# A change to a kernel

A Trainium2 kernel in raw Bass for eight cores. Each change is traced through the code before it is run; then its result is given, and at the end why.

## The inputs

From the reference program:

~~~python
D_MODEL = 1024
BATCH = 16
SEQ = 2048
DEPTH = 2
ATT_WIDTH = D_MODEL // 2
HEAD_DIM = 128
ATT_HEADS = ATT_WIDTH // HEAD_DIM
ROT_DIM = HEAD_DIM // 4
ROPE_THETA = 500000.0
MOBA_BLOCK = 256
MOBA_TOPK = 3
Q_CHUNK = 128
POOL_WIDTH = D_MODEL // 2
POOL_WINDOWS = (2, 4, 8, 16)
POOL_GROUPS = len(POOL_WINDOWS)
POOL_GROUP_W = POOL_WIDTH // POOL_GROUPS
EVEN_IN = 4 * ATT_WIDTH + 2 * POOL_WIDTH
S5_WIDTH = D_MODEL // 2
S5_GROUP_IN = 16
S5_GROUPS = S5_WIDTH // S5_GROUP_IN
S5_STATE = 64
CONV_WIDTH = D_MODEL // 2
CONV_K = 31
ODD_IN = 2 * S5_WIDTH + 3 * CONV_WIDTH
N_EVEN = (DEPTH + 1) // 2
N_ODD = DEPTH // 2
EPS = 1e-6
NEG = -1e30
def setup_inputs(seed: int = 0) -> dict:
    key = jax.random.key(seed)
    ks = jax.random.split(key, 24)
    nrm = jax.random.normal
    f32 = jnp.float32
    D = D_MODEL
    x = nrm(ks[0], (BATCH, SEQ, D), f32)
    pre_norm_g = 1.0 + 0.05 * nrm(ks[1], (DEPTH, D), f32)
    post_norm_g = 1.0 + 0.05 * nrm(ks[2], (DEPTH, D), f32)
    e_w_in = nrm(ks[3], (N_EVEN, D, EVEN_IN), f32) * D ** -0.5
    e_pool_w = nrm(ks[4], (N_EVEN, POOL_GROUPS, POOL_GROUP_W, POOL_GROUP_W), f32) * POOL_GROUP_W ** -0.5
    e_pool_scale = 1.0 + 0.05 * nrm(ks[5], (N_EVEN, POOL_WIDTH), f32)
    e_w_out = nrm(ks[6], (N_EVEN, ATT_WIDTH + POOL_WIDTH, D), f32) * (ATT_WIDTH + POOL_WIDTH) ** -0.5
    o_w_in = nrm(ks[7], (N_ODD, D, ODD_IN), f32) * D ** -0.5
    n_idx = jnp.arange(S5_STATE, dtype=f32)
    o_lam_re = -0.5 + 0.01 * nrm(ks[8], (N_ODD, S5_GROUPS, S5_STATE), f32)
    o_lam_im = math.pi * n_idx[None, None, :] + 0.01 * nrm(ks[9], (N_ODD, S5_GROUPS, S5_STATE), f32)
    o_log_dt = jax.random.uniform(ks[10], (N_ODD, S5_GROUPS), f32, math.log(1e-3), math.log(1e-1))
    o_b_re = nrm(ks[11], (N_ODD, S5_GROUPS, S5_STATE, S5_GROUP_IN), f32) * (2.0 * S5_GROUP_IN) ** -0.5
    o_b_im = nrm(ks[12], (N_ODD, S5_GROUPS, S5_STATE, S5_GROUP_IN), f32) * (2.0 * S5_GROUP_IN) ** -0.5
    o_c_re = nrm(ks[13], (N_ODD, S5_GROUPS, S5_GROUP_IN, S5_STATE), f32) * (2.0 * S5_STATE) ** -0.5
    o_c_im = nrm(ks[14], (N_ODD, S5_GROUPS, S5_GROUP_IN, S5_STATE), f32) * (2.0 * S5_STATE) ** -0.5
    o_d = nrm(ks[15], (N_ODD, S5_WIDTH), f32)
    o_glu_w = nrm(ks[16], (N_ODD, S5_WIDTH, 2 * S5_WIDTH), f32) * S5_WIDTH ** -0.5
    o_glu_b = 0.01 * nrm(ks[17], (N_ODD, 2 * S5_WIDTH), f32)
    o_dw = nrm(ks[18], (N_ODD, CONV_K, CONV_WIDTH), f32) * CONV_K ** -0.5
    o_ln_g = 1.0 + 0.05 * nrm(ks[19], (N_ODD, CONV_WIDTH), f32)
    o_ln_b = 0.01 * nrm(ks[20], (N_ODD, CONV_WIDTH), f32)
    o_pw = nrm(ks[21], (N_ODD, CONV_WIDTH, CONV_WIDTH), f32) * CONV_WIDTH ** -0.5
    o_w_out = nrm(ks[22], (N_ODD, S5_WIDTH + CONV_WIDTH, D), f32) * (S5_WIDTH + CONV_WIDTH) ** -0.5
    return {"x": x, "pre_norm_g": pre_norm_g, "post_norm_g": post_norm_g,
            "e_w_in": e_w_in, "e_pool_w": e_pool_w, "e_pool_scale": e_pool_scale, "e_w_out": e_w_out,
            "o_w_in": o_w_in, "o_lam_re": o_lam_re, "o_lam_im": o_lam_im, "o_log_dt": o_log_dt,
            "o_b_re": o_b_re, "o_b_im": o_b_im, "o_c_re": o_c_re, "o_c_im": o_c_im, "o_d": o_d,
            "o_glu_w": o_glu_w, "o_glu_b": o_glu_b, "o_dw": o_dw, "o_ln_g": o_ln_g, "o_ln_b": o_ln_b,
            "o_pw": o_pw, "o_w_out": o_w_out}
~~~

## The kernel

This version passes the check below. Parts that the changes do not touch are left out, as marked.

~~~python
import math
from contextlib import ExitStack
import numpy as np
import concourse.bass as bass
import concourse.mybir as mybir
from concourse.bass_utils import run_bass_kernel_spmd
F32 = mybir.dt.float32
BF16 = mybir.dt.bfloat16
I32 = mybir.dt.int32
ALU = mybir.AluOpType
AF = mybir.ActivationFunctionType
AX = mybir.AxisListType
D = 1024
SEQ = 2048
NB = 2
HD = 128
EPS = 1e-6
# ... lines 18 to 53 left out
    rc = np.zeros((128, 4, 16), np.float32)
# ... lines 55 to 69 left out
        cols = (n + 1) // 2 if half else n
# ... lines 71 to 78 left out
    def bf(self, name, *shape):
        return self.f(name, *shape, half=True)
def build():
# ... lines 82 to 87 left out
    post_g = dr("post_norm_g", [2, D])
# ... lines 89 to 92 left out
    o_w_in = dr("o_w_in", [D, 2560])
# ... lines 94 to 110 left out
    cw_d = dr("cw_scratch", [32, 128, 640], "Internal", BF16)
    cd = {k: dr("c_" + k, list(s)) for k, s in CONST_SHAPES.items()}
    with ExitStack() as top:
        uid = [0]
        def sbt(es, name, shape, dt):
            uid[0] += 1
            return es.enter_context(nc.sbuf_tensor(f"{name}_{uid[0]}", list(shape), dt))
        def sem(name):
            return top.enter_context(nc.semaphore(name))
        psd = [top.enter_context(nc.psum_tensor(f"psd{i}", [128, 1024], F32)) for i in range(3)]
        psf = [psd[i // 2][:, (i % 2) * 512:(i % 2 + 1) * 512] for i in range(6)]
        psf.append(top.enter_context(nc.psum_tensor("psf6", [128, 512], F32)))
        psb = top.enter_context(nc.psum_tensor("psb", [128, 1024], BF16))
        hT = sbt(top, "hT", [128, 8, SEQ], BF16)
        wr = [sbt(top, f"wr{i}", [128, 8, 512], BF16) for i in range(3)]
        xb = sbt(top, "xb", [128, 2, D], F32)
        hb2 = sbt(top, "hb", [128, 2 * D], BF16)
        hb = [hb2[:, 0:D], hb2[:, D:2 * D]]
        gt = sbt(top, "gt", [128, D], F32)
        nst = sbt(top, "nst", [128, 64], F32)
# ... lines 131 to 134 left out
        gbT = sbt(top, "gbT", [128, 4, SEQ], BF16)
        Y = sbt(top, "Y", [128, 4096], F32)
# ... lines 137 to 146 left out
        hn = [q16[:, i * 1024:(i + 1) * 1024] for i in range(4)]
# ... lines 148 to 157 left out
        s_const = sem("const")
        nx_ld = [sem(f"nx_ld{i}") for i in range(6)]
        n_g, n_sq, n_rt, n_rc, n_hb, n_tr, n_ht = [sem("n_" + k) for k in ("g", "sq", "rt", "rc", "hb", "tr", "ht")]
        i_c, i_rs, i_cp, i_ms, i_mm, i_act, i_dve, i_rot, i_r2, i_rp, i_qk, i_lv, i_halo, i_pmm, i_gb, i_ch = [
            sem("i_" + k) for k in ("c", "rs", "cp", "ms", "mm", "act", "dve", "rot", "r2", "rp", "qk", "lv", "halo", "pmm", "gb", "ch")]
        w_ld = [sem(f"w_ld{i}") for i in range(3)]
        a_cp, a_sq, a_nm, a_km, a_kx, a_kb, a_st, a_gt, a_sel, a_selT, a_mr, a_mrd = [
            sem("a_" + k) for k in ("cp", "sq", "nm", "km", "kx", "kb", "st", "gt", "sel", "selT", "mr", "mrd")]
        a_s, a_p, a_pv, a_ln, a_ri, a_ot, a_ga = [sem("a_" + k) for k in ("s", "p", "pv", "ln", "ri", "ot", "ga")]
        o_g, o_mm, o_sq, o_ad, o_rt, o_tm, o_x = [sem("o_" + k) for k in ("g", "mm", "sq", "ad", "rt", "tm", "x")]
        o_xr, o_st = [sem(f"o_xr{i}") for i in range(4)], [sem(f"o_st{i}") for i in range(4)]
        p_ld, p_ld1, p_sc, p_dve, p_pool, p_br, p_wc, p_K, p_wv, p_kmm, p_gtr, p_wr, p_cw, p_tabst, p_blst = [
            sem("p_" + k) for k in ("ld", "ld1", "sc", "dve", "pool", "br", "wc", "K", "wv", "kmm", "gtr", "wr", "cw",
                                    "tabst", "blst")]
        p_cwst = [sem(f"p_cwst{i}") for i in range(2)]
        y_ld = [sem(f"y_ld{i}") for i in range(4)]
        y_g, y_sq, y_rt, y_rc, y_hb, y_tr, y_ht = [sem("y_" + k) for k in ("g", "sq", "rt", "rc", "hb", "tr", "ht")]
# ... lines 175 to 200 stand in the diff
            elif name == "pw":
                dst, src = t[:, 0:4, :], o_pw
            elif name in cols:
                dst, src = t[:], o_w_in[:, cols[name] * 512:(cols[name] + 1) * 512]
            else:
                hf = int(name[2])
                dst, src = t[:], o_w_out[:, hf * 512:(hf + 1) * 512]
            e.dma_start(out=dst, in_=src.rearrange("(k p) n -> p k n", p=128)).then_inc(w_ld[j % 3], 16)
        NI = 160
        def l1_stats(e, j, tt):
# ... lines 211 to 216 left out
                e.wait_ge(o_x, 16 + tt + 1)
            if tt >= 4:
                e.wait_ge(y_tr, o - 3)
            src = xn[tt % 4] if j else tm[tt % 4]
            e.activation(out=hn[tt % 4], in_=src, func=AF.Square, accum_out=nst[:, c0:c0 + 1]).then_inc(y_sq, 1)
            e.wait_ge(y_sq, o + 1)
            e.activation(out=nst[:, c0 + 1:c0 + 2], in_=nst[:, c0:c0 + 1], func=AF.Ln, scale=1.0 / D, bias=EPS).then_inc(y_rc, 1)
            e.wait_ge(y_rc, o + 1)
            e.activation(out=nst[:, c0 + 2:c0 + 3], in_=nst[:, c0 + 1:c0 + 2], func=AF.Exp, scale=-0.5).then_inc(y_rt, 1)
        def l1_scale(e, j, tt):
            e.wait_ge(y_rt, 16 * j + tt + 1)
            src = xn[tt % 4] if j else tm[tt % 4]
            e.scalar_tensor_tensor(out=hn[tt % 4], in0=src, scalar=nst[:, 4 * tt + 2:4 * tt + 3], in1=g1[:], op0=ALU.mult, op1=ALU.mult).then_inc(y_hb, 1)
        def l1_turn(e, j, tt):
# ... lines 231 to 235 left out
            for k in range(8):
                ins = e.transpose(out=psb[:, k * 128:(k + 1) * 128], in_=hn[tt % 4][:, k * 128:(k + 1) * 128], identity=identb[:])
            ins.then_inc(y_tr, 1)
        def l1_ht(e, j, tt):
# ... lines 240 to 246 stand in the diff
                w1_ready(e, "su", j)
            e.wait_ge(y_ht, 16 * j + 4 * c + 4)
# ... lines 249 to 258 left out
                ins = e.matmul(bank[:, :], lhsT=w1tile("su", j)[:, k, m * 128:(m + 1) * 128], rhs=hT[:, k, c * 512:(c + 1) * 512], start=(k == 0), stop=(k == 7))
# ... lines 260 to 268 left out
        def su_rest(e, j, tt0):
            for n in range(4, 16):
                if tt0 < 16 and n % 2 == 0:
# ... lines 272 to 282 stand in the diff
                return x_d[r, tt * 128:(tt + 1) * 128, :], out_d[r, tt * 128:(tt + 1) * 128, :]
# ... lines 284 to 322 left out
        def layer0(block):
# ... lines 324 to 367 left out
            wc4 = blq[:, :, 512:1024].rearrange("p a (g r m) -> p a g r m", g=2, r=2)
# ... lines 369 to 374 stand in the diff
            at_act = {s0[q] + (0, 2, 5, 9, 13, 17)[st]: (q, st) for q in range(4) for st in range(6)}
# ... lines 376 to 380 left out
            def w_ready(e, name, b):
                j = 8 * b + W.index(name)
                e.wait_ge(w_ld[j % 3], 16 * (j // 3 + 1))
# ... lines 384 to 388 left out
            def _(e):
                def scale_rows(call, tt):
# ... lines 391 to 396 stand in the diff
                        e.wait_ge(i_rot, 32 * b + q + 1)
# ... lines 398 to 453 left out
                        e.tensor_tensor(out=Mrow[:, 1024 + hf * 512:1536 + hf * 512], in0=psf[hf][:], in1=stab[:, hf * 512:(hf + 1) * 512], op=ALU.subtract).then_inc(a_mrd, 1)
# ... lines 455 to 474 stand in the diff
# ... lines 475 to 477 left out
# ... lines 478 to 488 stand in the diff
                        ins = e.scalar_tensor_tensor(out=mi, in0=src[:, 16:528], scalar=1.0 / w, in1=u[:, 16:528], op0=ALU.mult, op1=ALU.subtract)
                        if c == 0:
                            e.tensor_tensor(out=src[:, 0:16], in0=src[:, 16:32], in1=rcnt[:, g * 16:(g + 1) * 16], op=ALU.mult).then_inc(i_ch, 1)
# ... lines 492 to 658 left out
                def attend(b):
                    for hq in range(16):
# ... lines 661 to 663 left out
# ... lines 664 to 671 stand in the diff
                    else:
# ... lines 673 to 687 stand in the diff
# ... lines 688 to 692 left out
            def _(e):
                e.dma_start(out=identf[:], in_=cd["ident"][:, :]).then_inc(s_const, 16)
                e.dma_start(out=gt[:], in_=pre_g[0:1, :].partition_broadcast(128)).then_inc(n_g, 16)
                def xload(call, tt):
                    i = norm_slot(call, tt)
                    e.dma_start(out=xs[i], in_=x_d[call, tt * 128:(tt + 1) * 128, :]).then_inc(nx_ld[i], 16)
# ... lines 699 to 705 stand in the diff
# ... lines 706 to 755 left out
# ... lines 756 to 762 stand in the diff
                        hf = int(name[2])
                        src = e_w_out[:, hf * 512:(hf + 1) * 512]
                    e.dma_start(out=wr[j % 3][:], in_=src.rearrange("(k p) n -> p k n", p=128)).then_inc(w_ld[j % 3], 16)
# ... lines 766 to 829 left out
            def _(e):
                def tr(call, tt):
                    e.wait_ge(n_hb, 16 * call + tt + 1)
                    if call + tt == 0:
                        e.wait_ge(s_const, 17)
                    if call or tt:
                        e.wait_ge(n_ht, 16 * call + tt)
                    for k in range(8):
                        ins = e.transpose(out=psb[:, k * 128:(k + 1) * 128], in_=hb[tt % 2][:, k * 128:(k + 1) * 128], identity=identb[:])
                    ins.then_inc(n_tr, 1)
                def group(b, n, name, q):
# ... lines 841 to 847 stand in the diff
                        e.wait_ge(i_dve, 32 * b + p - 15)
                    else:
                        e.wait_ge(i_act, 64 * b + 16 + p - 47)
                    w, m, c = wtile(name, b), q // 4, q % 4
                    for k in range(8):
                        if name == "v":
                            ins = e.matmul(psf[4 + n % 3][:], lhsT=hT[:, k, q * 128:(q + 1) * 128], rhs=w[:, k, :], start=(k == 0), stop=(k == 7))
                        else:
                            ins = e.matmul(psf[4 + n % 3][:], lhsT=w[:, k, m * 128:(m + 1) * 128], rhs=hT[:, k, c * 512:(c + 1) * 512],
                                           start=(k == 0), stop=(k == 7))
                    ins.then_inc(i_mm, 1)
                def rot(b, q):
# ... lines 860 to 863 left out
                    elif b:
# ... lines 865 to 871 stand in the diff
                    else:
                        e.wait_ge(i_r2, 32 * (b + 1))
                    e.matmul(psf[2 + q % 2][:], lhsT=poolw[:, g, :], rhs=mt[q % 2], start=True, stop=True).then_inc(i_pmm, 1)
# ... lines 875 to 890 left out
                def choice(b):
                    e.wait_ge(a_sel, 36 * (b + 1))
                    e.wait_ge(a_km, 8 * (b + 1))
                    for i8 in range(8):
# ... lines 895 to 909 stand in the diff
# ... lines 910 to 929 left out
# ... lines 930 to 942 stand in the diff
# ... lines 943 to 971 left out
                def attend(b):
# ... lines 973 to 989 left out
# ... lines 990 to 996 stand in the diff
                        if b == 1:
                            setup_pe(n)
                        qc, h, kt = items[n]
                        hq = 4 * qc + h
                        off = max(0, kt * 128 - qc * 512)
                        last = kt == 4 * qc + 3
# ... lines 1003 to 1012 stand in the diff
# ... lines 1013 to 1035 left out
            def _(e):
                def stats(call, tt):
                    i, o = norm_slot(call, tt), 16 * call + tt
                    e.wait_ge(nx_ld[i], 16 * norm_used(call, tt))
                    if o >= 2:
                        e.wait_ge(n_tr, o - 1)
                    c0 = 4 * tt
                    e.activation(out=hb[tt % 2], in_=xs[i], func=AF.Square, accum_out=nst[:, c0:c0 + 1]).then_inc(n_sq, 1)
                    e.wait_ge(n_sq, o + 1)
# ... lines 1045 to 1053 stand in the diff
                def project(b):
                    if b == 0:
                        stats(0, 0)
                    for q in range(16):
# ... lines 1058 to 1068 stand in the diff
                        bk = group(b, 16 + q)
# ... lines 1070 to 1092 left out
                    for q in range(16):
                        bk = group(b, 64 + 2 * q)
                        if q >= 2:
# ... lines 1096 to 1102 stand in the diff
                        e.wait_ge(p_ld, 16 * 9)
                        e.activation(out=dtv, in_=dtB, func=AF.Exp).then_inc(p_sc, 1)
# ... lines 1105 to 1143 left out
                def attend(b):
                    oi = NI * b
                    def hq_sum(hq):
# ... lines 1147 to 1149 left out
                        e.activation(out=lns, in_=psf[4 + hq % 2][:], func=AF.Ln).then_inc(a_ln, 1)
                        if hq:
# ... lines 1152 to 1173 stand in the diff
                def output(b):
                    for tt in range(16):
                        out_square(e, b, tt)
# ... lines 1177 to 1189 stand in the diff
                    output(b)
        def layer1(block):
# ... lines 1192 to 1194 left out
            r8 = Region(R8)
# ... lines 1196 to 1202 stand in the diff
            sg = [r8.bf("sg", 512), ry.bf("sg", 512)]
            U = q16[:, 0:8192].rearrange("p (g k) -> p g k", g=32)
            c16 = q16[:, 8192:16384].rearrange("p (c t) -> p c t", c=4)
# ... lines 1206 to 1229 left out
            def ring_uses(b, p, n):
                return len(range(p % n, 16, n)) * b + p // n + 1
            @block.sync
            def _(e):
# ... lines 1234 to 1241 left out
                def tbload(b, p):
                    if p >= 4:
                        e.wait_ge(s_x, 32 * b + 2 * (p - 3))
                    elif b:
                        e.wait_ge(s_x, 32 * b)
# ... lines 1247 to 1257 stand in the diff
                    for p in range(3):
                        cwload(b, p)
                def mix(b):
                    blload(b, 0)
                    blload(b, 1)
                    for ct in range(4):
                        e.wait_ge(l_su, 16 * b + 13 + ct)
                        for g8 in range(8):
# ... lines 1266 to 1271 stand in the diff
                            e.wait_ge(l_g, 16 * b + 4 * ct + 4)
                            for g8 in range(8):
                                e.dma_start(out=GU[:, 8 * ct + g8, 4:260], in_=gdT[16 * g8:16 * g8 + 16, ct, :].rearrange("i (s k) -> i s k", s=8)).then_inc(g_in[ct], 16)
                        if s in ys:
# ... lines 1276 to 1282 left out
                            for u in range(2):
                                g8 = 2 * q + u
                                e.dma_start(out=A[16 * g8:16 * g8 + 16, ct, :].rearrange("i (s k) -> i s k", s=8), in_=U[:, 2 * p + u, :]).then_inc(u_out, 16)
# ... lines 1286 to 1293 stand in the diff
                                e.dma_start(out=c16[16 * g8:16 * g8 + 16, ct, :].rearrange("i (s k) -> i s k", s=8), in_=GU[:, 2 * p + u, 4:260]).then_inc(c_out[ct], 16)
                e.wait_ge(a_ga, 32)
                e.wait_ge(a_pv, 2 * NI)
# ... lines 1297 to 1306 stand in the diff
                    if b + 1 < NB:
# ... lines 1308 to 1326 left out
            def _(e):
                def back(b, p):
# ... lines 1329 to 1338 left out
                        e.wait_ge(s_y, 16 * b + p - 1)
# ... lines 1340 to 1347 stand in the diff
                    if b:
                        e.wait_ge(y_hb, 32)
# ... lines 1350 to 1386 left out
                    if b + 1 < NB:
                        loadl1(e, "su", b + 1)
                    for tt in range(16):
# ... lines 1390 to 1397 stand in the diff
                    for k in range(8):
                        ins = e.matmul(bank[:], lhsT=w[:, k, m * 128:(m + 1) * 128], rhs=hT[:, k, c * 512:(c + 1) * 512], start=(k == 0), stop=(k == 7))
                    ins.then_inc(l_mm, 1)
# ... lines 1401 to 1414 stand in the diff
                    q = 2 * (s % 8) + j
# ... lines 1416 to 1429 left out
                    ins.then_inc(s_v, 1)
# ... lines 1431 to 1444 stand in the diff
                    if p >= 2:
# ... lines 1446 to 1455 left out
                def stats(b, c):
                    if c == 0:
                        e.wait_ge(c_sq, 4 * (b + 1))
                        e.wait_ge(s_d, 32 * (b + 1))
                    elif c >= 2:
                        e.wait_ge(c_dv, 8 * b + 2 * (c - 1))
                    for ct in range(4):
                        e.matmul(psf[c % 2][:], lhsT=ones512[:], rhs=c16[:, ct, c * 512:(c + 1) * 512], start=(ct == 0), stop=(ct == 3))
                    for ct in range(4):
                        ins = e.matmul(psf[(4, 2)[c % 2]][:], lhsT=ones512[:], rhs=c2[:, ct, c * 512:(c + 1) * 512], start=(ct == 0), stop=(ct == 3))
                    ins.then_inc(c_ln, 1)
                def pointwise(b, n):
# ... lines 1468 to 1477 stand in the diff
                    c, mt = n // 4, n % 4
# ... lines 1479 to 1532 left out
            def _(e):
# ... lines 1534 to 1561 left out
                for b in range(NB):
                    for s in range(32):
# ... lines 1564 to 1570 left out
# ... lines 1571 to 1582 stand in the diff
                        e.activation(out=sgf[n % 2], in_=psf[5 + n % 2][:], func=AF.Sigmoid, bias=glub[:, 4 + mt:5 + mt]).then_inc(s_sg, 1)
# ... lines 1584 to 1589 left out
                    for tt in range(16):
                        if b + 1 < NB and tt + 1 < 16:
# ... lines 1592 to 1603 stand in the diff
# ... lines 1604 to 1631 left out
                def variance(b, c):
# ... lines 1633 to 1636 left out
                    e.tensor_tensor(out=m2[:, c, :], in0=psf[(4, 2)[c % 2]][:], in1=m2[:, c, :], op=ALU.subtract).then_inc(c_dv, 1)
                def gate(b, n):
# ... lines 1639 to 1645 stand in the diff
                            scan(b, vs.index(s))
# ... lines 1647 to 1653 left out
                    def normalise(n):
                        e.wait_ge(c_lv, 16 * b + n + 1)
                        e.tensor_tensor(out=u1[n % NU], in0=u1[n % NU], in1=m2[:, n // 4, :], op=ALU.mult).then_inc(c_u, 1)
                    for n in range(16):
                        mt = n % 4
                        e.wait_ge(s_sg, 16 * b + n + 1)
                        if n >= 2:
# ... lines 1661 to 1682 stand in the diff
# ... lines 1683 to 1736 left out
~~~

## The check

Each version is built for the chip and then run in the instruction-level simulator with its race detector on. The run must end, and the outputs must be finite and agree with the reference within bounds. A version can fail by a data race, a semaphore race, a deadlock, NaN or inf, wrong values, a read of memory that it has not written, or a refusal by the build. The simulator fills memory that was never written with NaN and refuses most reads of bytes that still belong to an earlier tile. The race detector takes semaphore waits and drains, with what follows from them, as order. Queue order serves between TensorE's matmuls and transposes, except in the row-tile case below; on another engine it does not order a compute instruction's write after an earlier compute instruction's read, whatever the distance. It also counts as data races, when nothing orders them, two engines on one PSUM bank and 32-partition quadrant, reads included; two matmuls from different row tiles of one tiling mode into one bank and quadrant; and two Pool instructions in which different Q7 cores both read or both write the same 16 partitions, the cores being counted from each operand's start partition. A wait on an engine's compute instruction covers its earlier compute instructions. Most reads of SBUF or PSUM bytes last written under another tensor's name are refused, padding included.

## Change 1, to the kernel above

~~~diff
--- before.py
+++ after.py
@@ -175,26 +175,36 @@
         z_g = sem("z_g")
         l_mm, l_su, l_sg, l_g, l_gt = [sem("l_" + k) for k in ("mm", "su", "sg", "g", "gt")]
         u_in, g_in, c_out = [[sem(f"{k}{i}") for i in range(4)] for k in ("u_in", "g_in", "c_out")]
-        bl_ld, tb_ld, cw_ld = [[sem(f"{k}{i}") for i in range(n)] for k, n in (("bl_ld", 5), ("tb_ld", 4), ("cw_ld", 3))]
+        bl_ld, tb_ld, cw_ld = [[sem(f"{k}{i}") for i in range(n)] for k, n in (("bl_ld", 5), ("tb_ld", 4), ("cw_ld", 4))]
         s_ms, s_mg, s_v, s_p, s_r, s_z, s_q, s_x, s_y, s_d, u_out, s_gm, s_sg, s_tg, s_gc = [
             sem("s_" + k) for k in ("ms", "mg", "v", "p", "r", "z", "q", "x", "y", "d", "uo", "gm", "sg", "tg", "gc")]
         c_cv, c_cp, c_sq, c_ln, c_mean, c_dv, c_lv, c_u, c_rs, c_sn, c_pm, c_gd = [
             sem("c_" + k) for k in ("cv", "cp", "sq", "ln", "mean", "dv", "lv", "u", "rs", "sn", "pm", "gd")]
         W = ["v", "q", "k", "ga", "pu", "gb", "wo0", "wo1"]
         W1 = ["su", "cb", "ca", "gc", "gd", "glu", "pw", "wo0", "wo1"]
+        order = [(0, k, b) for b in range(NB) for k in W] + [(1, k, b) for b in range(NB) for k in W1]
+        def loads_to(layer, name, b):
+            j = order.index((layer, name, b))
+            return j, sum(4 if order[i][0] and order[i][1] in ("cb", "ca") else 1 for i in range(j % 3, j, 3))
         def wtile(name, b):
-            return wr[(8 * b + W.index(name)) % 3]
+            return wr[order.index((0, name, b)) % 3]
         def w_ready(e, name, b):
-            j = 8 * b + W.index(name)
-            e.wait_ge(w_ld[j % 3], 16 * (j // 3 + 1))
+            j, n = loads_to(0, name, b)
+            e.wait_ge(w_ld[j % 3], 16 * (n + 1))
         def w1tile(name, b):
-            return wr[(16 + 9 * b + W1.index(name)) % 3]
-        def w1_ready(e, name, b):
-            j = 16 + 9 * b + W1.index(name)
-            e.wait_ge(w_ld[j % 3], 16 * (j // 3 + 1))
+            return wr[order.index((1, name, b)) % 3]
+        def w1_ready(e, name, b, piece=0):
+            j, n = loads_to(1, name, b)
+            e.wait_ge(w_ld[j % 3], 16 * (n + piece + 1))
+        def load_halves(e, b):
+            for m in range(4):
+                for name, col in (("cb", 3), ("ca", 2)):
+                    j = order.index((1, name, b))
+                    e.dma_start(out=wr[j % 3][:, :, m * 128:(m + 1) * 128],
+                                in_=o_w_in[:, col * 512 + m * 128:col * 512 + (m + 1) * 128].rearrange("(k p) n -> p k n", p=128)).then_inc(w_ld[j % 3], 16)
         def loadl1(e, name, b):
-            cols = {"su": 0, "gc": 1, "ca": 2, "cb": 3, "gd": 4}
-            j = 16 + 9 * b + W1.index(name)
+            cols = {"su": 0, "gc": 1, "gd": 4}
+            j = order.index((1, name, b))
             t = wr[j % 3]
             if name == "glu":
                 dst, src = t[:, :, :].rearrange("p k n -> p (k n)").rearrange("p (k n) -> p k n", k=4), o_glu_w
@@ -240,7 +250,7 @@
             e.wait_ge(y_tr, 16 * j + tt + 1)
             if tt == 0:
                 e.wait_ge(*((l_mm, 80) if j else (p_gtr, 8)))
-            e.activation(out=hT[:, :, tt * 128:(tt + 1) * 128], in_=psb[:, :].rearrange("p (k t) -> p k t", k=8), func=AF.Copy).then_inc(y_ht, 1)
+            e.tensor_copy(out=hT[:, :, tt * 128:(tt + 1) * 128], in_=psb[:, :].rearrange("p (k t) -> p k t", k=8)).then_inc(y_ht, 1)
         def su_group(e, j, n):
             c, m = n // 4, n % 4
             if n == 0:
@@ -272,11 +282,8 @@
                     l1_turn(e, j, tt0)
                     tt0 += 1
                 su_group(e, j, n)
-        def su_evict_rest(e, j, tt0):
+        def su_evict_rest(e, j):
             for n in range(4, 16):
-                if tt0 < 16 and n % 2 == 0:
-                    l1_ht(e, j, tt0)
-                    tt0 += 1
                 su_evict(e, j, n)
         def out_rows(r, tt):
             if r < 2:
@@ -369,6 +376,8 @@
             base = Y[:, 3584:4096].rearrange("p (a r k) -> p a r k", a=16, r=2)
             tabq = Y[:, 0:2048].rearrange("p (a r k) -> p a r k", a=4, r=2)
             psbF = psb[:, :].bitcast(F32)
+            pool_at = [(3 - q % 4, q // 4) for q in range(16)]
+            halo = Y[:, 3648:3712].rearrange("p (g t) -> p g t", g=4)
             at = {}
             s0 = (40, 78, 106, 135)
             at_pe = {s0[q] + 3 + 4 * st: (q, st) for q in range(4) for st in range(4)}
@@ -391,6 +400,9 @@
                     i, o = norm_slot(call, tt), 16 * call + tt
                     e.wait_ge(n_rt, o + 1)
                     e.scalar_tensor_tensor(out=hb[tt % 2], in0=xs[i], scalar=nst[:, 4 * tt + 2:4 * tt + 3], in1=gt[:], op0=ALU.mult, op1=ALU.mult).then_inc(n_hb, 1)
+                def turn(call, tt):
+                    e.wait_ge(n_tr, 16 * call + tt + 1)
+                    e.tensor_copy(out=hT[:, :, tt * 128:(tt + 1) * 128], in_=psb[:, :].rearrange("p (k t) -> p k t", k=8)).then_inc(n_ht, 1)
                 def rope(b):
                     def tail(q):
                         c, r = q % 4, q % 2
@@ -455,20 +467,24 @@
                 def pools(b):
                     ch = 44 * b
                     def gate(q):
-                        g, c = q // 4, q % 4
+                        g, c = pool_at[q]
                         e.wait_ge(i_pmm, 16 * b + q + 1)
                         e.wait_ge(i_act, 64 * b + 32 + 2 * q + 2)
                         e.scalar_tensor_tensor(out=gbT[:, g, c * 512:(c + 1) * 512], in0=psf[2 + q % 2][:], scalar=pscale[:, g:g + 1],
                                                in1=gbT[:, g, c * 512:(c + 1) * 512], op0=ALU.mult, op1=ALU.mult).then_inc(i_gb, 1)
                     e.wait_ge(a_mr, b + 1)
-                    e.memset(ub[0][:, 0:16], 0.0).then_inc(i_halo, 1)
                     for q in range(16):
-                        g, c = q // 4, q % 4
+                        g, c = pool_at[q]
                         if q >= 1:
                             gate(q - 1)
-                        u, un, mi, w = ub[q % 2], ub[(q + 1) % 2], mt[q % 2], (2, 4, 8, 16)[g]
+                        u, mi, w = ub[q % 2], mt[q % 2], (2, 4, 8, 16)[g]
+                        if c:
+                            e.wait_ge(i_halo, 32 * b + 2 * q - 6)
+                            e.tensor_copy(out=u[:, 0:16], in_=halo[:, g, :]).then_inc(i_halo, 1)
+                        else:
+                            e.memset(u[:, 0:16], 0.0).then_inc(i_halo, 1)
                         e.wait_ge(i_act, 64 * b + 32 + 2 * q + 1)
-                        e.wait_ge(i_halo, 16 * b + q + 1)
+                        e.wait_ge(i_halo, 32 * b + 2 * q + 1)
                         src = u
                         for lv in range(g + 1):
                             sh = 1 << lv
@@ -478,11 +494,7 @@
                             e.tensor_tensor(out=lev[lv % 2][:, lo:528], in0=src[:, lo:528], in1=src[:, lo - sh:528 - sh], op=ALU.add).then_inc(i_ch, 1)
                             ch += 1
                             src = lev[lv % 2]
-                        if q < 15:
-                            if (q + 1) % 4 == 0:
-                                e.memset(un[:, 0:16], 0.0).then_inc(i_halo, 1)
-                            else:
-                                e.tensor_copy(out=un[:, 0:16], in_=u[:, 512:528]).then_inc(i_halo, 1)
+                        e.tensor_copy(out=halo[:, g, :], in_=u[:, 512:528]).then_inc(i_halo, 1)
                         e.wait_ge(i_ch, ch)
                         if q >= 2:
                             e.wait_ge(i_pmm, 16 * b + q - 1)
@@ -664,8 +676,12 @@
                         if hq:
                             e.wait_ge(a_ga, 16 * b + hq)
                         e.tensor_tensor(out=ot, in0=psf[2 + hq % 2][:], in1=rinv, op=ALU.mult).then_inc(a_ot, 1)
+                        if b == 0 and hq:
+                            turn(1, hq - 1)
                         if b == 1:
                             setup_dve(hq)
+                    if b == 0:
+                        turn(1, 15)
                 def output(b):
                     if b == 0:
                         e.wait_ge(o_g, 16)
@@ -673,15 +689,24 @@
                         e.wait_ge(y_g, 16)
                     for tt in range(16):
                         out_scale(e, b, tt)
-                        if b == 1 and tt >= 1:
-                            l1_scale(e, 0, tt - 1)
+                        if b == 1:
+                            if tt >= 3:
+                                l1_ht(e, 0, tt - 3)
+                            if tt >= 1:
+                                l1_scale(e, 0, tt - 1)
                     if b == 1:
+                        l1_ht(e, 0, 13)
                         l1_scale(e, 0, 15)
+                        l1_ht(e, 0, 14)
+                        l1_ht(e, 0, 15)
                 e.wait_ge(s_const, 16)
                 e.tensor_copy(out=identb[:], in_=identf[:]).then_inc(s_const, 1)
                 e.wait_ge(n_g, 16)
                 for tt in range(16):
                     scale_rows(0, tt)
+                    if tt:
+                        turn(0, tt - 1)
+                turn(0, 15)
                 for b in range(NB):
                     rope(b)
                     bounds(b)
@@ -699,7 +724,9 @@
                 def rope_s():
                     e.dma_start(out=ropeS, in_=cd["ropeS"][:, :]).then_inc(i_rs, 16)
                 for tt in range(16):
-                    if tt >= 6:
+                    if tt == 2:
+                        w_ready(e, "v", 0)
+                    elif tt >= 6:
                         e.wait_ge(n_hb, tt - 5)
                     xload(0, tt)
                     if tt == 5:
@@ -756,7 +783,7 @@
             def _(e):
                 cols = {"v": 2, "q": 0, "k": 1, "ga": 3, "pu": 4, "gb": 5}
                 def loadw(name, b):
-                    j = 8 * b + W.index(name)
+                    j = order.index((0, name, b))
                     if name in cols:
                         src = e_w_in[:, cols[name] * 512:(cols[name] + 1) * 512]
                     else:
@@ -841,7 +868,7 @@
                     p = n - 3
                     if p < 0:
                         if b:
-                            e.wait_ge(o_tm, 16 * b)
+                            e.wait_ge(o_tm, 16 * b - 1)
                     elif p < 16:
                         e.wait_ge(i_act, 64 * b + p + 1)
                     elif p < 48:
@@ -865,7 +892,7 @@
                         e.wait_ge(o_tm, 16 * b)
                     e.matmul(psf[2 + q % 2][:], lhsT=p32, rhs=qkT[:, j, c * 512:(c + 1) * 512], start=True, stop=True).then_inc(i_rot, 1)
                 def poolmm(b, q):
-                    g, c = q // 4, q % 4
+                    g, c = pool_at[q]
                     e.wait_ge(i_lv, 16 * b + q + 1)
                     if q >= 2:
                         e.wait_ge(i_gb, 16 * b + q - 1)
@@ -895,15 +922,16 @@
                         ins = e.transpose(out=psf[i8 // 4][:, (i8 % 4) * 128:(i8 % 4 + 1) * 128], in_=selall[:, i8, :, :].rearrange("p h n -> p (h n)"), identity=identf[:])
                     ins.then_inc(a_selT, 1)
                 def project(b):
-                    w_ready(e, "v", b)
                     if b == 0:
                         tr(0, 0)
+                        w_ready(e, "v", b)
                         for q in range(16):
                             if q + 1 < 16:
                                 tr(0, q + 1)
                             e.wait_ge(n_ht, q + 1)
                             group(b, q, "v", q)
                     else:
+                        w_ready(e, "v", b)
                         e.wait_ge(n_ht, 16 * (b + 1))
                         for q in range(16):
                             group(b, q, "v", q)
@@ -930,13 +958,13 @@
                     w_ready(e, "pu", b)
                     w_ready(e, "gb", b)
                     for q in range(16):
-                        group(b, 64 + 2 * q, "pu", q)
-                        group(b, 65 + 2 * q, "gb", q)
+                        g, c = pool_at[q]
+                        group(b, 64 + 2 * q, "pu", 4 * g + c)
+                        group(b, 65 + 2 * q, "gb", 4 * g + c)
                         if q:
                             poolmm(b, q - 1)
                         if q == 5:
                             choice(b)
-                    poolmm(b, 15)
                 def setup_pe(n):
                     if n not in at_pe:
                         return
@@ -990,7 +1018,8 @@
                     e.wait_ge(a_mrd, 2 * (b + 1))
                     scores(0)
                     scores(1)
-                    e.wait_ge(i_gb, 16 * (b + 1))
+                    poolmm(b, 15)
+                    e.wait_ge(i_gb, 16 * b + 15)
                     for n in range(NI):
                         if n + 2 < NI:
                             scores(n + 2)
@@ -1003,10 +1032,14 @@
                         e.wait_ge(a_p, oi + n + 1)
                         if kt == 0 and hq >= 2:
                             e.wait_ge(a_ot, 16 * b + hq - 1)
+                        elif kt == 0 and hq == 1:
+                            e.wait_ge(i_gb, 16 * (b + 1))
                         e.matmul(psf[2 + hq % 2][:, off:512], lhsT=Vt[:, kt, h * 128:(h + 1) * 128], rhs=PT[n % 3][:, off:512], start=(kt == 0), stop=last)
                         e.matmul(psf[4 + hq % 2][:, off:512], lhsT=onesb[:], rhs=PT[n % 3][:, off:512], start=(kt == 0), stop=last).then_inc(a_pv, 1)
-                        if last and b == 0:
-                            tr(1, hq)
+                        if last and b == 0 and hq:
+                            tr(1, hq - 1)
+                    if b == 0:
+                        tr(1, 15)
                 def output(b):
                     w_ready(e, "wo0", b)
                     w_ready(e, "wo1", b)
@@ -1045,9 +1078,6 @@
                     e.activation(out=nst[:, c0 + 1:c0 + 2], in_=nst[:, c0:c0 + 1], func=AF.Ln, scale=1.0 / D, bias=EPS).then_inc(n_rc, 1)
                     e.wait_ge(n_rc, o + 1)
                     e.activation(out=nst[:, c0 + 2:c0 + 3], in_=nst[:, c0 + 1:c0 + 2], func=AF.Exp, scale=-0.5).then_inc(n_rt, 1)
-                def turn(call, tt):
-                    e.wait_ge(n_tr, 16 * call + tt + 1)
-                    e.activation(out=hT[:, :, tt * 128:(tt + 1) * 128], in_=psb[:, :].rearrange("p (k t) -> p k t", k=8), func=AF.Copy).then_inc(n_ht, 1)
                 def group(b, n):
                     e.wait_ge(i_mm, 96 * b + n + 1)
                     return psf[4 + n % 3][:]
@@ -1058,11 +1088,8 @@
                         if b == 0:
                             if q == 0:
                                 stats(0, 1)
-                                turn(0, 0)
                             if q + 2 < 16:
                                 stats(0, q + 2)
-                            if q + 1 < 16:
-                                turn(0, q + 1)
                         bk = group(b, q)
                         e.activation(out=Vt[:, q, :], in_=bk, func=AF.Copy).then_inc(i_act, 1)
                     for q in range(32):
@@ -1096,7 +1123,8 @@
                             e.wait_ge(i_lv, 16 * b + q - 1)
                         e.activation(out=ub[q % 2][:, 16:528], in_=bk, func=AF.Copy).then_inc(i_act, 1)
                         bk = group(b, 65 + 2 * q)
-                        e.activation(out=gbT[:, q // 4, (q % 4) * 512:(q % 4 + 1) * 512], in_=bk, func=AF.Silu).then_inc(i_act, 1)
+                        g, c = pool_at[q]
+                        e.activation(out=gbT[:, g, c * 512:(c + 1) * 512], in_=bk, func=AF.Silu).then_inc(i_act, 1)
                 def setup_act(n):
                     if n == 6:
                         e.activation(out=ones512[:], in_=onesb[:], func=AF.Copy, scale=1.0 / 512).then_inc(p_sc, 1)
@@ -1152,22 +1180,20 @@
                             e.wait_ge(a_ot, 16 * b + hq)
                         e.wait_ge(a_ln, 16 * b + hq + 1)
                         e.activation(out=rinv, in_=lns, func=AF.Exp, scale=-1.0).then_inc(a_ri, 1)
-                        if b == 0:
-                            turn(1, hq)
                     if b:
                         e.wait_ge(o_x, 16 * b)
                     for n in range(NI):
                         qc, h, kt = items[n]
                         hq = 4 * qc + h
                         off = max(0, kt * 128 - qc * 512)
-                        if kt == 0 and b == 0:
-                            stats(1, hq)
                         e.wait_ge(a_s, oi + n + 1)
                         if n >= 3:
                             e.wait_ge(a_pv, oi + n - 2)
                         e.activation(out=PT[n % 3][:, off:512], in_=(psf[0], psf[1], psf[6])[n % 3][:, off:512], func=AF.Exp, scale=scale).then_inc(a_p, 1)
                         if kt == 1 and hq:
                             hq_sum(hq - 1)
+                        elif kt == 2 and b == 0:
+                            stats(1, hq)
                         if b == 1:
                             setup_act(n)
                     hq_sum(15)
@@ -1177,13 +1203,11 @@
                         if b == 1:
                             if tt >= 1:
                                 l1_stats(e, 0, tt - 1)
-                            if tt >= 3:
-                                l1_ht(e, 0, tt - 3)
                             if 11 <= tt <= 14:
                                 su_evict(e, 0, tt - 11)
                     if b == 1:
                         l1_stats(e, 0, 15)
-                        su_evict_rest(e, 0, 13)
+                        su_evict_rest(e, 0)
                 for b in range(NB):
                     project(b)
                     attend(b)
@@ -1196,7 +1220,7 @@
             tab = [r8.f("tab", 2, 256) for i in range(4)]
             r8.f("g1", 1024)
             GU = r8.bf("GU", 32, 260)
-            cw = [r8.bf("cw", 2, 640) for i in range(3)]
+            cw = [r8.bf("cw", 2, 640) for i in range(3)] + [gt[:, 0:640].bitcast(BF16).rearrange("p (c n) -> p c n", c=2)]
             ry = Region(Y[:, :])
             blob = [ry.bf("blob", 1280) for i in range(5)]
             X = [ry.bf("X", 2, 258) for i in range(2)]
@@ -1247,11 +1271,11 @@
                         e.wait_ge(c_sn, 16 * b)
                     e.dma_start(out=tab[p % 4], in_=tab_d[p]).then_inc(tb_ld[p % 4], 16)
                 def cwload(b, p):
-                    if p >= 3:
-                        e.wait_ge(c_cv, 16 * b + p - 2)
+                    if p >= 4:
+                        e.wait_ge(c_cv, 16 * b + p - 3)
                     elif b:
                         e.wait_ge(c_cv, 16 * b)
-                    e.dma_start(out=cw[p % 3], in_=cw_d[2 * p:2 * p + 2].rearrange("c p n -> p c n")).then_inc(cw_ld[p % 3], 16)
+                    e.dma_start(out=cw[p % 4], in_=cw_d[2 * p:2 * p + 2].rearrange("c p n -> p c n")).then_inc(cw_ld[p % 4], 16)
                 def early(b):
                     for p in range(4):
                         tbload(b, p)
@@ -1266,6 +1290,7 @@
                             e.dma_start(out=U[:, 8 * ct + g8, :], in_=A[16 * g8:16 * g8 + 16, ct, :].rearrange("i (s k) -> i s k", s=8)).then_inc(u_in[ct], 16)
                     for p in range(2, 5):
                         blload(b, p)
+                    cwload(b, 3)
                     for s in range(32):
                         if s in (4, 8, 12, 16):
                             ct = s // 4 - 1
@@ -1286,8 +1311,8 @@
                         if s in cs:
                             p = cs.index(s)
                             ct, q = p // 4, p % 4
-                            if p + 3 < 16:
-                                cwload(b, p + 3)
+                            if p + 4 < 16:
+                                cwload(b, p + 4)
                             e.wait_ge(c_cp, 16 * b + p + 1)
                             for u in range(2):
                                 g8 = 2 * q + u
@@ -1297,10 +1322,10 @@
                 for b in range(NB):
                     early(b)
                     all_stored(e, 1 + b)
-                    if b == 0:
-                        e.wait_ge(o_tm, 32)
-                        e.dma_start(out=gt[:], in_=post_g[1:2, :].partition_broadcast(128)).then_inc(z_g, 16)
+                    e.wait_ge(o_tm, 16 * (b + 2))
                     mix(b)
+                    e.wait_ge(c_cv, 16 * (b + 1))
+                    e.dma_start(out=gt[:], in_=post_g[1:2, :].partition_broadcast(128)).then_inc(z_g, 16)
                     e.wait_ge(s_y, 16 * (b + 1))
                     res_load(e, 2 + b, 0)
                     res_load(e, 2 + b, 1)
@@ -1340,8 +1365,7 @@
                     e.tensor_tensor(out=X[i][:, 0, 1:257], in0=Q1[:, 0, :], in1=Q2[:, 1, :], op=ALU.subtract).then_inc(s_x, 1)
                     e.tensor_tensor(out=X[i][:, 1, 1:257], in0=Q1[:, 1, :], in1=Q2[:, 0, :], op=ALU.add).then_inc(s_x, 1)
                 e.wait_ge(o_mm, 32)
-                loadl1(e, "cb", 0)
-                loadl1(e, "ca", 0)
+                load_halves(e, 0)
                 for b in range(NB):
                     mm = 80 * b
                     all_stored(e, 1 + b)
@@ -1390,8 +1414,7 @@
                         out_add(e, 2 + b, tt)
                     if b + 1 < NB:
                         e.wait_ge(o_mm, 16 * (b + 3))
-                        loadl1(e, "cb", b + 1)
-                        loadl1(e, "ca", b + 1)
+                        load_halves(e, b + 1)
             @block.tensor
             def _(e):
                 def group(bank, w, m, c):
@@ -1401,14 +1424,13 @@
                 def slot_group(b, s, j):
                     if s == 0:
                         e.wait_ge(l_su, 16 * (b + 1))
-                        if j == 0:
-                            w1_ready(e, "cb", b)
-                            w1_ready(e, "ca", b)
                     elif j == 0:
                         e.wait_ge(*((l_sg, 16 * b + s) if s <= 16 else (l_gt, 32 * b + 2 * (s - 17) + 1)))
                     else:
                         e.wait_ge(*((l_g, 16 * b + s) if s <= 16 else (l_gt, 32 * b + 2 * (s - 17) + 2)))
                     if s < 16:
+                        if s % 4 == 0:
+                            w1_ready(e, ("cb", "ca")[j], b, s // 4)
                         group(psf[5 + j], w1tile(("cb", "ca")[j], b), s // 4, s % 4)
                         return
                     name = "gc" if s < 24 else "gd"
@@ -1431,14 +1453,14 @@
                 def convolve(b, p):
                     if p % 4 == 0:
                         e.wait_ge(g_in[p // 4], 128 * (b + 1))
-                    e.wait_ge(cw_ld[p % 3], 16 * ring_uses(b, p, 3))
+                    e.wait_ge(cw_ld[p % 4], 16 * ring_uses(b, p, 4))
                     if p:
                         e.wait_ge(c_cp, 16 * b + p)
                     else:
                         e.wait_ge(s_mg, b + 1)
                     for u in range(2):
                         for d in range(5):
-                            ins = e.matmul(psf[4][:, u * 256:(u + 1) * 256], lhsT=cw[p % 3][:, u, d * 128:(d + 1) * 128],
+                            ins = e.matmul(psf[4][:, u * 256:(u + 1) * 256], lhsT=cw[p % 4][:, u, d * 128:(d + 1) * 128],
                                            rhs=GU[:, 2 * p + u, 4 - d:260 - d], start=(d == 0), stop=(d == 4))
                     ins.then_inc(c_cv, 1)
                 def Y(b, p):
@@ -1468,10 +1490,10 @@
                     c, mt = n // 4, n % 4
                     if mt == 0:
                         e.wait_ge(c_sn, 16 * b + 4 * (c + 1))
-                    if n >= 2:
-                        e.wait_ge(c_gd, 16 * b + n - 1)
+                    if n >= 3:
+                        e.wait_ge(c_gd, 16 * b + n - 2)
                     for ct in range(4):
-                        ins = e.matmul(psf[3 + n % 2][:], lhsT=w1tile("pw", b)[:, ct, mt * 128:(mt + 1) * 128], rhs=c16[:, ct, c * 512:(c + 1) * 512],
+                        ins = e.matmul(psf[2 + n % 3][:], lhsT=w1tile("pw", b)[:, ct, mt * 128:(mt + 1) * 128], rhs=c16[:, ct, c * 512:(c + 1) * 512],
                                        start=(ct == 0), stop=(ct == 3))
                     ins.then_inc(c_pm, 1)
                 def glu(b, n):
@@ -1571,12 +1593,13 @@
                         if s >= 29:
                             means(b, s - 29)
                     means(b, 3)
-                    e.wait_ge(c_dv, 8 * (b + 1))
-                    e.activation(out=m2, in_=m2, func=AF.Ln, bias=EPS).then_inc(c_rs, 1)
-                    e.wait_ge(c_rs, 2 * b + 1)
-                    e.activation(out=m2, in_=m2, func=AF.Exp, scale=-0.5).then_inc(c_rs, 1)
                     for n in range(16):
                         mt = n % 4
+                        if n == 4:
+                            e.wait_ge(c_dv, 8 * (b + 1))
+                            e.activation(out=m2, in_=m2, func=AF.Ln, bias=EPS).then_inc(c_rs, 1)
+                            e.wait_ge(c_rs, 2 * b + 1)
+                            e.activation(out=m2, in_=m2, func=AF.Exp, scale=-0.5).then_inc(c_rs, 1)
                         e.wait_ge(s_gm, 16 * b + n + 1)
                         if n >= 2:
                             e.wait_ge(s_tg, 16 * b + n - 1)
@@ -1592,12 +1615,10 @@
                             l1_stats(e, 1, tt + 1)
                         out_square(e, 2 + b, tt)
                         if b + 1 < NB:
-                            if tt >= 2:
-                                l1_ht(e, 1, tt - 2)
                             if 11 <= tt <= 14:
                                 su_evict(e, 1, tt - 11)
                     if b + 1 < NB:
-                        su_evict_rest(e, 1, 14)
+                        su_evict_rest(e, 1)
             @block.vector
             def _(e):
                 def gmul(b, s):
@@ -1639,7 +1660,7 @@
                     c, mt = n // 4, n % 4
                     e.wait_ge(c_pm, 16 * b + n + 1)
                     x = gdT[:, mt, c * 512:(c + 1) * 512]
-                    e.tensor_tensor(out=x, in0=psf[3 + n % 2][:], in1=x, op=ALU.mult).then_inc(c_gd, 1)
+                    e.tensor_tensor(out=x, in0=psf[2 + n % 3][:], in1=x, op=ALU.mult).then_inc(c_gd, 1)
                 for b in range(NB):
                     for s in range(32):
                         if s in vs:
@@ -1661,22 +1682,26 @@
                             e.wait_ge(s_gc, 16 * b + n - 1)
                         e.scalar_tensor_tensor(out=tgf[n % 2], in0=psf[n % 2][:], scalar=glub[:, mt:mt + 1], in1=sgf[n % 2],
                                                op0=ALU.add, op1=ALU.mult).then_inc(s_tg, 1)
-                        if n == 0:
+                        if n == 5:
                             e.wait_ge(c_rs, 2 * (b + 1))
-                        if n < NU:
-                            normalise(n)
+                        if 5 <= n < 5 + NU:
+                            normalise(n - 5)
                     for n in range(NU, 16):
                         normalise(n)
-                        if n >= 12:
-                            gate(b, n - 12)
-                    for n in range(4, 16):
+                        if n >= 10:
+                            gate(b, n - 10)
+                    for n in range(6, 16):
                         gate(b, n)
-                    if b == 0:
-                        e.wait_ge(z_g, 16)
+                    e.wait_ge(z_g, 16 * (b + 1))
                     for tt in range(16):
                         if b + 1 < NB:
                             l1_scale(e, 1, tt)
                         out_scale(e, 2 + b, tt)
+                        if b + 1 < NB and tt >= 2:
+                            l1_ht(e, 1, tt - 2)
+                    if b + 1 < NB:
+                        l1_ht(e, 1, 14)
+                        l1_ht(e, 1, 15)
         with nc.Block() as block:
             layer0(block)
             layer1(block)
~~~

### Trace

1. The hunks, in order.
- Semaphores and loads: `cw_ld` grows to 4; `loads_to` counts loads per `w_ld` slot; `load_halves` sends cb and ca as four column pieces each.
- hT evictions (`l1_ht`, `turn`) move from ACT to DVE and read `psb`; `su_evict_rest` loses its turns.
- Pool order becomes `pool_at`, with a `halo` buffer in Y[3648:3712].
- DVE attend/output loops gain `turn` and `l1_ht`. SP waits for "v" at tt == 2.
- First groups of b=1 wait `o_tm` 16b-1. `poolmm(b, 15)` moves into attend, and the `i_gb` wait drops to 16b+15. `tr(1, ...)` lags by one hq.
- ACT: Silu index by `pool_at`; `stats(1, hq)` at kt == 2.
- Layer 1: `cw[3]` aliases gt; gt is reloaded per b; cb/ca waits go by piece; `pw` uses psf[2..4]; the m2 Ln/Exp moves to n == 4; normalise and gate shift.

2. Pool order. `pool_at[q]` gives g=3,2,1,0 for c=0, then c=1, and so on. Each q increments `i_halo` twice, 32 per b. At q=4 the wait 2q-6 = 2 covers the halo write of q=0, the same g=3. At q=15 it waits 24, which is the end of q=11. The start copy is waited for by 2q+1, so the later write of `halo[:, g]` follows its read. `i_ch` still totals 40+4 = 44. Does lev[0] get rewritten under the previous `mi`? `gate(q - 1)` waits `i_pmm`, whose matmul waited `i_lv`; closed. ACT's rewrite of ub waits `i_lv` q-1, which follows the halo copy of q-2; closed.

3. Halo bytes. Each g is written at c=0 before its first read at c=1. They share Y with `base`, whose writer is left out; no overlap in time is shown.

4. turn on DVE. For call 0: `scale_rows(0, tt)`, then `turn(0, tt-1)`. `tr` waits `n_ht` 16·call+tt, so psb is not overwritten while read. Call 1: PE issues `tr(1, hq-1)` after the last kt of hq, and DVE turns it after ot of hq. stats(1, hq) needs `n_tr` 16+hq-1, given by tr(1, hq-2), issued after hq-1. No cycle. Every hq has at least 4 kt, so kt == 2 exists. DVE may read PSUM and write bf16 to SBUF. Reads of hT by earlier matmuls precede the transpose that `n_tr` reports; closed.

5. l1_ht on DVE. In output(1) DVE runs tt=3: out_scale, l1_ht(0), l1_scale(2); the tail is l1_ht(13), l1_scale(15), l1_ht(14), l1_ht(15). The tt == 0 wait for `p_gtr` 8 or `l_mm` 80 still stands in it. ACT's su evictions need matmuls that need `y_ht` from DVE, and DVE has no direct wait for those evictions here. The body of l1_turn is left out; no cycle shows.

6. poolmm(15) and the banks. group n uses psf[4 + n%3]: n=93 psf[4], 94 psf[5], 95 psf[6]. The Silu of n=95 is `i_act` 64b+64. PE now waits `i_lv` 16b+16, whose DVE chain waited `i_act` 64b+63, and `i_gb` 16b+15, whose gate(14) waited 64b+62. Neither covers 64b+64. The loop then issues scores(2), into psf[6]. The old wait for 16(b+1) covered it through gate(15). Lines 973 to 989, with the body of scores, are left out and may wait there. This is an open suspicion of a PE write beside an ACT read of one bank. psf[2] (gate 14) and psf[3] (hq=1 waits `i_gb` 16) are covered.

7. o_tm 16b-1. psd[2] spans psf[4] and psf[5]; which tt used it last stands in left-out lines. An index tt%3 would make it tt=14, covered by 15.

8. cw[3] in gt. 640 F32 columns bitcast to 1280 BF16, viewed 2x640, matching `cw_d`. The tensor's name is unchanged. SP waits `o_tm` 16(b+2) before mix: 32, then 48, so DVE has finished with gt. Load 7 waits `c_cv` 16b+4, after convolve 3. post_g returns after `c_cv` 16(b+1), and DVE waits `z_g` 16(b+1). Closed.

9. pw banks and order. stats c=3 fills psf[2]; pointwise n=0 follows `c_sn`, after the variance through normalise. n ≥ 3 waits `c_gd` n-2, the gate of n-3, on the same bank. ACT makes `c_rs` at n == 4 before the gate of n=5 that DVE waits at; no cycle. Gate(0) and gate(1) are issued only if NU ≤ 10, and NU's definition is left out.

10. The counts of `loads_to`. order.index for (1, "cb", 0) is 17 and for ca 18, so slots 2 and 0. For cb, the earlier loads i=2,5,8,11,14 each count 1: n=5. The waits are w_ld[2] ≥ 96, 112, 128, 144 for piece 0 to 3. The next load in slot 2 is j=20 (gd): n=9, wait 160. Totals are consistent.

11. The pieces in flight. `load_halves` issues eight DMAs with nothing between them:
`.then_inc(w_ld[j % 3], 16)`.
Four cb pieces target w_ld[2] at once, four ca pieces w_ld[0]. PE waits at s=0:
`e.wait_ge(w_ld[j % 3], 16 * (n + piece + 1))`, that is 96 with the count at 80.
Is the 96 reached only by piece 0? The Trainium skill (DMA: Bandwidth & Descriptors) says that engines finish independently, each posting +1, and that with two DMAs in flight on one semaphore a wait for 16·(k+1) can pass before DMA k has landed. Completion is not FIFO within a queue. So pieces 1, 2 and 3 can supply part or all of the 16 increments, and the matmul of m=0 may read `wr[2][:, :, 0:128]` before it lands. Pieces 1 and 2 repeat this at 112 and 128; only 144 is a full total.

12. Does anything order the pieces? No wait stands between the `dma_start` calls, and PE sends nothing back between them. Other streams differ: cw, tab, blob and xload use one semaphore per slot, while u_in and g_in wait only for the total of 128. The race is therefore new and holds in both b.

13. Weighing. The partial waits of step 11 are fully printed and stand on every schedule. Step 6 would be a data race, earlier in the run, but its deciding lines are left out. The NU question is unseen too. The forecast is a semaphore race on `w_ld` at the first cb or ca piece wait, with the psf[6] race the alternative.

Verdict before the run: it fails with a semaphore race (chance of passing: 8 in 100).

### Result

The version failed with a semaphore race.

~~~text
SemaphoreRace: PE (I-11693) waits for semaphore $132 w_ld2 >= 96, which can be met by Pool (I-11138) (incremented it to 96) and also by Pool (I-11144) (incremented it to 144): on hardware the wait may pass after either.
~~~

## Trying a fix

Step 11 found this: `w_ld2 >= 96` is its piece-0 wait at b=0, and the increments to 96 and 144 are cb pieces 0 and 3. The pieces must be ordered per semaphore, for ca too. Step 6's open Silu of group 95 before `scores(2)` likely needs an `i_act` wait.

~~~diff
--- before.py
+++ after.py
@@ -200,5 +200,7 @@
             for m in range(4):
                 for name, col in (("cb", 3), ("ca", 2)):
-                    j = order.index((1, name, b))
+                    j, n = loads_to(1, name, b)
+                    if m:
+                        e.wait_ge(w_ld[j % 3], 16 * (n + m))
                     e.dma_start(out=wr[j % 3][:, :, m * 128:(m + 1) * 128],
                                 in_=o_w_in[:, col * 512 + m * 128:col * 512 + (m + 1) * 128].rearrange("(k p) n -> p k n", p=128)).then_inc(w_ld[j % 3], 16)
@@ -1021,4 +1023,5 @@
                     poolmm(b, 15)
                     e.wait_ge(i_gb, 16 * b + 15)
+                    e.wait_ge(i_act, 64 * (b + 1))
                     for n in range(NI):
                         if n + 2 < NI:
~~~

Pool issues piece m only after `16 * (n + m)`, so on `w_ld2` the counts 96, 112, 128 and 144 each precede the next piece, and PE's partial waits become exact. Totals and semaphores stay unchanged, and Pool waits only for its own DMAs. `i_act` reaches 64(b+1) from ACT without anything PE issues later. The remaining risk is a fault in left-out lines, such as NU, the `halo` bytes or `o_tm` 16b-1, so a pass is likelier than not. Chance of passing: 72 in 100.

The patched version passed the check.

The run confirms that, with both added waits, nothing else fails the check (not run on a chip). On `w_ld2` at b=0 the added waits are 96, 112 and 128; the count of 144 is the total after the last piece, so no piece follows it. The piece waits cure the fault, keep four separately awaited pieces per tile, and give up overlap: at most one cb and one ca piece are in flight, and Pool is held between them. The `i_act` wait rests on a guess at the left-out body of `scores`; no run tested it alone, so it may be surplus.

## Why change 1 failed

For a wait for at least a count that counts DMA increments, an increment that it did not count is safe only when ordered after the wait or after the increments that it counted; DMAs back to back on one semaphore are neither. Before the change each tile came by one DMA, awaited at its full count. The Trainium skill (DMA: Bandwidth & Descriptors) reports stale data on trn2 from such sharing, so a chip could read a column piece of `wr[2]` before it lands (not run).

The trace in hindsight. Steps 10 and 11 decided it, and their counts agree with the message. Step 12 holds in that nothing printed orders the pieces; its remark on `u_in` rests on a wait that is not printed.
Step 3 left open the use of `base`, whose bytes in Y include those of `halo`. Step 6 rested on the left-out body of `scores`, step 7 on an assumed tt%3 index, step 9 on the unseen NU. The patched version left the lines of steps 3, 7 and 9 as they were and passed, so no fault shows there in the check. It added an `i_act` wait at the place of step 6, so its pass does not tell whether psf[6] was at risk without it.

To carry over. When one DMA load is split into pieces issued back to back on one semaphore, check each wait: any value below the total of all pieces in flight does not show which piece landed. Pieces that are awaited at different times need either a semaphore each or a wait between their issues, so that they do not share one while in flight together.
